# A change to a kernel

A Trainium2 kernel in raw Bass. Each change is traced through the code before it is run; then its result is given, and at the end why.

## The inputs

From the reference program:

~~~python
D_MODEL = 1024
BATCH = 1
SEQ = 1024
DEPTH = 1
ATTN_HEADS = 16
ATTN_KV_HEADS = 4
ATTN_HEAD_DIM = 64
ATTN_GROUPS = ATTN_HEADS // ATTN_KV_HEADS
ATTN_WIDTH = ATTN_HEADS * ATTN_HEAD_DIM
ATTN_KV_WIDTH = ATTN_KV_HEADS * ATTN_HEAD_DIM
WINDOW = 128
ATTN_BLOCK = 128
MLSTM_HEADS = 8
MLSTM_QK_DIM = 64
MLSTM_V_DIM = 128
MLSTM_QK_WIDTH = MLSTM_HEADS * MLSTM_QK_DIM
MLSTM_V_WIDTH = MLSTM_HEADS * MLSTM_V_DIM
MLSTM_CHUNK = 64
CONV_WIDTH = 4
FORGET_BIAS_LO = 3.0
FORGET_BIAS_HI = 6.0
M_INIT = -1e30
RMS_EPS = 1e-6
SPLIT_SIZES = (ATTN_WIDTH, ATTN_KV_WIDTH, ATTN_KV_WIDTH, ATTN_WIDTH,
               MLSTM_QK_WIDTH, MLSTM_QK_WIDTH, MLSTM_V_WIDTH, MLSTM_HEADS, MLSTM_HEADS,
               MLSTM_V_WIDTH, MLSTM_V_WIDTH, D_MODEL, D_MODEL)
SPLIT_IDX = tuple(sum(SPLIT_SIZES[:i + 1]) for i in range(len(SPLIT_SIZES) - 1))
PROJ_WIDTH = sum(SPLIT_SIZES)
F_GATE_OFFSET = sum(SPLIT_SIZES[:8])
kernel_name = 'hybrid_swa_sink_mlstm_gated_merge'
def setup_inputs(seed: int = 0) -> dict:
    key = jax.random.key(seed)
    ks = jax.random.split(key, 12)
    nrm = jax.random.normal
    x = nrm(ks[0], (BATCH, SEQ, D_MODEL), jnp.float32)
    norm_w = 1.0 + 0.02 * nrm(ks[1], (DEPTH, D_MODEL), jnp.float32)
    w_in = nrm(ks[2], (DEPTH, D_MODEL, PROJ_WIDTH), jnp.float32) * (D_MODEL ** -0.5)
    b_in = 0.01 * nrm(ks[3], (DEPTH, PROJ_WIDTH), jnp.float32)
    b_in = b_in.at[:, F_GATE_OFFSET:F_GATE_OFFSET + MLSTM_HEADS].add(
        jnp.linspace(FORGET_BIAS_LO, FORGET_BIAS_HI, MLSTM_HEADS, dtype=jnp.float32))
    attn_sinks = 0.5 * nrm(ks[4], (DEPTH, ATTN_HEADS), jnp.float32)
    conv_w = nrm(ks[5], (DEPTH, CONV_WIDTH, 2 * MLSTM_QK_WIDTH), jnp.float32) * (CONV_WIDTH ** -0.5)
    conv_b = 0.01 * nrm(ks[6], (DEPTH, 2 * MLSTM_QK_WIDTH), jnp.float32)
    mlstm_norm_w = 1.0 + 0.02 * nrm(ks[7], (DEPTH, MLSTM_V_WIDTH), jnp.float32)
    w_branch_attn = nrm(ks[8], (DEPTH, ATTN_WIDTH, D_MODEL), jnp.float32) * (ATTN_WIDTH ** -0.5)
    w_branch_mlstm = nrm(ks[9], (DEPTH, MLSTM_V_WIDTH, D_MODEL), jnp.float32) * (MLSTM_V_WIDTH ** -0.5)
    w_out = nrm(ks[10], (DEPTH, D_MODEL, D_MODEL), jnp.float32) * (D_MODEL ** -0.5)
    final_norm_w = 1.0 + 0.02 * nrm(ks[11], (D_MODEL,), jnp.float32)
    return {'x': x, 'norm_w': norm_w, 'w_in': w_in, 'b_in': b_in, 'attn_sinks': attn_sinks,
            'conv_w': conv_w, 'conv_b': conv_b, 'mlstm_norm_w': mlstm_norm_w,
            'w_branch_attn': w_branch_attn, 'w_branch_mlstm': w_branch_mlstm,
            'w_out': w_out, 'final_norm_w': final_norm_w}
def setup_inputs(seed=0):
    import zlib
    import numpy as np
    out = dict(_drawn_inputs(seed))
    spreads = {}
    factors = {'norm_w': 6.757,
     'attn_sinks': 200.0,
     'conv_b': 64.0,
     'mlstm_norm_w': 110.849,
     'final_norm_w': 22.621}
    for name, (base, spread) in spreads.items():
        noise = np.random.default_rng([zlib.crc32(name.encode()), seed]).standard_normal(out[name].shape)
        drawn = base * np.exp(spread * noise) if base else spread * noise
        out[name] = __import__('jax').numpy.asarray(drawn.astype(out[name].dtype))
    for name, factor in factors.items():
        out[name] = (out[name] * factor).astype(out[name].dtype)
    return out
~~~

## The kernel

This version passes the check below. Parts that the changes do not touch are left out, as marked.

~~~python
import concourse.bass as bass
from concourse import mybir
from contextlib import ExitStack
F32 = mybir.dt.float32
F32R = mybir.dt.float32r
BF16 = mybir.dt.bfloat16
I8 = mybir.dt.int8
ALU = mybir.AluOpType
ACT = mybir.ActivationFunctionType
AXX = mybir.AxisListType.X
ds = bass.ds
P = 128
D = 1024
T = 1024
KT = D // P
NB = T // P
HEADS, KV, HD = 16, 4, 64
GR = HEADS // KV
MH, MK, MV = 8, 64, 128
PAIRS = MH // 2
EPS = 1e-6
NEG = -1e30
BANK = 512
Q0, K0, V0, Z0 = 0, 1024, 1280, 1536
MQ0, MK0, MV0, MI0, MF0, MO0, MZ0, GA0, GM0 = 2560, 3072, 3584, 4608, 4616, 4624, 5648, 6672, 7696
R_Q, R_K, R_V, R_Z, R_MQ, R_MK, R_MV, R_O, R_MZ, R_GA, R_GM = 0, 8, 10, 12, 20, 24, 28, 36, 44, 52, 60
R_NORM, R_MNORM, R_CONVW, R_CONVB, ROWS = 68, 76, 84, 116, 124
S1, S2, S3, S4, S5 = 0, 5, 29, 37, 77
S6 = 85
GATES = 1
TERMS = 3
MMS = 2 * KT * TERMS
COPIED = 5
def slot(t):
    return t % 2
def until(eng, sem, value):
    if isinstance(value, int) and value <= 0:
        return
    eng.wait_ge(sem, value)
def later(i):
    return not (isinstance(i, int) and i == 0)
def looped(eng, count, body):
    body(0)
    with eng.Fori(1, count) as i:
        body(i)
def build(nc, x, norm_w, w_in, b_in, sinks, conv_w, conv_b, mnorm_w, wba, wbm, w_out, fnorm_w, out):
    ctx = ExitStack()
    with ctx:
        def sb(name, shape, dt=F32, stack=None):
            return (stack or ctx).enter_context(nc.sbuf_tensor(name, shape, dt))
        def sem(name):
            return ctx.enter_context(nc.semaphore(name))
        hT_hi = sb("hT_hi", [P, KT, T], F32R)
        hT_lo = sb("hT_lo", [P, KT, T], F32R)
        w_raw = sb("w_raw", [P, 2, KT, P])
        w_hi = [sb(f"w_hi{s}", [P, KT, P], F32R) for s in range(2)]
        w_lo = [sb(f"w_lo{s}", [P, KT, P], F32R) for s in range(2)]
        ev = [sb(f"ev{s}", [P, T]) for s in range(2)]
        ident = sb("ident", [P, P])
        ident_b = sb("ident_b", [P, P], BF16)
        par = sb("par", [P, ROWS])
        par_half = sb("par_half", [P, ROWS])
        from_prev = sb("from_prev", [P, P], I8)
        cur_T = sb("cur_T", [P, P])
        prev_T = sb("prev_T", [P, P])
        causal = sb("causal", [P, P], BF16)
        ones_r = sb("ones_r", [40, P], F32R)
        head_col = sb("head_col", [40, MH])
        pair_mask = sb("pair_mask", [MH, PAIRS, NB])
        decay_rows = sb("decay_rows", [MH, PAIRS, NB])
        decay_tab = sb("decay_tab", [P, PAIRS, NB])
        gate_bias = sb("gate_bias", [40, 1])
        sink_tab = sb("sink_tab", [P, HEADS])
        zero_col = sb("zero_col", [P, 1])
        neg_col = sb("neg_col", [P, 1])
# ... lines 76 to 90 left out
        def aliased(groups):
            made = []
            for g in groups:
                with ExitStack() as st:
                    made.append([sb(*a, stack=st) for a in g])
            return made
# ... lines 97 to 99 left out
        ctx.enter_context(nc.sbuf_tensor("hold_gates", [P, 5, 2 * P], F32))
        (xs,), gt, (U,), (wo_hi,) = aliased([
            [("xs", [P, NB, T])],
            [(f"gt{i}", [P, T]) for i in range(7)] + [("gt_r", [P, T], F32R)],
            [("U", [P, KT, T])],
            [("wo_hi", [P, KT, T], F32R)]])
        ctx.enter_context(nc.sbuf_tensor("hold_u", [P, KT, T], F32))
        att, (u_hi, u_lo), ml, (merged, wo_lo, th1), (_, wo_raw) = aliased([
            [("k_dup", [P, KV, T]), ("v_tok", [P, NB, KV * HD]), ("k_hi", [P, T], F32R), ("k_lo", [P, T], F32R), ("v_head", [P, NB, HD]),
             ("q_split", [P, GR, T], F32R), ("silu_z", [P, 2, T]),
             ("probs0", [P, GR, P]), ("probs1", [P, GR, P]), ("pT_cur", [P, GR, P]), ("pT_prev", [P, GR, P])],
            [("u_hi", [P, KT, T], F32R), ("u_lo", [P, KT, T], F32R)],
            [("raw_q", [P, T + 3]), ("raw_k", [P, T + 3]), ("mq_pad", [P, 2, T]), ("mk_T", [P, T]),
             ("v1", [P, NB, 2, MV + 1]), ("h_tok", [P, NB, 2, MV + 1]), ("gates", [P, 2, T]), ("z_buf", [P, T]),
             ("tanh_buf", [P, T]), ("dmat", [P, 2, P]), ("s_T", [P, 2, P]), ("inter", [P, 2, MV + 1]),
             ("k_w", [P, 2, MK]), ("state", [P, MV + 1]), ("c_heads", [40, 2, T], F32R), ("junk", [P, MV])],
            [("merged", [P, KT, T]), ("wo_lo", [P, KT, T], F32R), ("th1", [P, T])],
            [("under_merged", [P, KT, T]), ("wo_raw", [P, KT, T])]])
        k_dup, v_tok, k_hi, k_lo, v_head, q_split, silu_z, probs0, probs1, pT_cur, pT_prev = att
        probs = [probs0, probs1]
        param_rows = pT_prev[:, 0, :]
        ones8 = pT_cur[0:MH, 0, :]
        parity_sel = pT_cur[0:MH, 1, :]
        (raw_q, raw_k, mq_pad, mk_T, v1, h_tok, gates, z_buf, tanh_buf, dmat, s_T, inter, k_w, state,
         c_heads, junk) = ml
        g_i, g_f, g_t1, g_t2, g_t3, g_t4, g_t5 = gt[:7]
        c_hi = gt[7]
        ps = ctx.enter_context(nc.psum_tensor("ps", [P, 8, BANK], F32))
        BANKS = [[0, 2, 4, 5, 6, 7, 1, 3], [4, 5, 1, 3, 6, 7, 4, 5]]
        FRESH = 6
        X = [4, 5, 6, 7]
        def dense_ps(t):
            return ps[:, 2 * slot(t):2 * slot(t) + 2, :].rearrange("p b n -> p (b n)")
        scr_a = nc.dram_tensor("branch_a_scratch", [KT, P, T], F32).ap()
        scr_g = nc.dram_tensor("tanh_gm_scratch", [KT, P, T], F32).ap()
        params_in = sem("params_in")
        bias_in = sem("bias_in")
        x_in = [sem(f"x_in{t}") for t in range(NB)]
        gate_slot_clear = sem("gate_slot_clear")
        w_in_sem = [sem(f"w_landed{s}") for s in range(2)]
        w_split = sem("w_split")
# ... lines 141 to 191 left out
        m_decay = sem("m_decay")
# ... lines 193 to 195 left out
        m_state = sem("m_state")
# ... lines 197 to 242 left out
        def _(sp):
# ... lines 244 to 260 left out
            def weights(t0, tiles):
                cols = [c if isinstance(c, int) else sp.snap(c) for _, _, c in tiles]
                need = [n if isinstance(n, int) else sp.snap(n) for n in (t0 + j - 1 for j, _, _ in tiles)]
                for (j, src, _), c, n in zip(tiles, cols, need):
                    until(sp, w_split, n)
                    sp.sem_inc(sp_passed, 1)
                    s = slot(S2 + j)
                    sp.dma_start(w_raw[:, s], src[:, :, ds(c, P)]).then_inc(w_in_sem[s], 16)
# ... lines 269 to 283 left out
            def branch_m_step(i):
# ... lines 285 to 292 left out
                for j in range(2):
                    if later(i):
                        sp.wait_ge(wo_split, used[j])
                    sp.wait_ge(gm_out[j], stored)
                    sp.dma_start(th_gm[j][:], scr_g[ds(rows[j], 1)].rearrange("a p n -> p (a n)")).then_inc(th_in[j], 16)
                    row = ds(rows[j], 1)
                    sp.dma_start(merged[:, row, :], scr_a[row].rearrange("a p n -> p a n")).then_inc(merged_in[j], 16)
# ... lines 300 to 336 left out
        def _(pool):
            gate_raw = w_raw[:, slot(GATES), :, 0:P // 2]
            nc.gpsimd.memset(sumsq[:], 0.0)
            nc.gpsimd.memset(gate_raw, 0.0).then_inc(gate_slot_clear, 1)
            def triangle(dst, inside, outside, base, free_step, chan):
                nc.gpsimd.memset(dst, inside)
                pool.drain()
                nc.gpsimd.affine_select(out=dst, in_=dst, compare_op=ALU.is_ge, fill=outside, base=base,
                                        pattern=[[free_step, P]], channel_multiplier=chan)
            nc.gpsimd.memset(ident[:], 0.0)
            nc.gpsimd.memset(zero_col[:], 0.0)
            nc.gpsimd.memset(neg_col[:], NEG)
            pool.drain()
            nc.gpsimd.affine_select(out=ident[:], in_=ident[:], compare_op=ALU.not_equal, fill=1.0, base=0,
                                    pattern=[[-1, P]], channel_multiplier=1)
            triangle(from_prev[:], 1.0, 0.0, -1, 1, -1)
            triangle(cur_T[:], 1.0, 0.0, 0, 1, -1)
            triangle(prev_T[:], 1.0, 0.0, -1, -1, 1)
            triangle(causal[:], 0.0, NEG, 0, 1, -1)
            nc.gpsimd.tensor_copy(ident_b[:], ident[:])
            nc.gpsimd.memset(ones_r[:].bitcast(F32), 1.0)
            nc.gpsimd.memset(ones8, 1.0)
            nc.gpsimd.memset(head_col[:], 0.0)
            nc.gpsimd.memset(parity_sel, 0.0)
            nc.gpsimd.memset(pair_mask[:], 1.0)
            pool.drain()
            for first in (0, 32):
                nc.gpsimd.affine_select(out=head_col[:], in_=head_col[:], compare_op=ALU.not_equal, fill=1.0,
                                        base=-first, pattern=[[-1, MH]], channel_multiplier=1)
# ... lines 366 to 376 left out
            def split(src, hi, lo):
                nc.gpsimd.tensor_tensor(hi, src, zero_col[:].to_broadcast(list(src.shape)), ALU.add)
                pool.drain()
                nc.gpsimd.tensor_tensor(lo, src, hi.bitcast(F32), ALU.subtract).then_inc(w_split, 1)
            def landed(t):
                return 16 * (t // 2 + 1) + (16 if t >= GATES and slot(t) == slot(GATES) else 0)
            def flat(a):
                return a.rearrange("p k n -> p (k n)")
            def split_tiles(first, i, per):
                for j in range(per):
                    s, t = slot(first + j), first + per * i + j
                    pool.wait_ge(w_in_sem[s], landed(first + j) + 8 * per * i)
                    until(pool, tile_done, t - 1)
                    if isinstance(t, int) and t == GATES:
                        split(gate_raw, w_hi[s][:, :, 0:P // 2], w_hi[s][:, :, P // 2:P])
                    else:
                        split(flat(w_raw[:, s]), flat(w_hi[s][:]), flat(w_lo[s][:]))
# ... lines 394 to 400 left out
        def _(pe):
            def dense(t, s, lo, hi, rhs_hi=hT_hi, rhs_lo=hT_lo, gate=None, halves=False, half_way=None):
                for m in range(lo, hi):
# ... lines 404 to 414 left out
                    if half_way is not None and m == MMS // 2 - 1:
                        mm.then_inc(half_way, 1)
                if hi == MMS:
                    mm.then_inc(tile_done, 1)
            gate_from = 0
            pe.wait_ge(consts_made, 1)
            pe.wait_ge(params_in, 16 * 6)
            nc.tensor.transpose(ps[:, X[3], 0:ROWS], param_rows[0:ROWS, :], ident[0:ROWS, 0:ROWS]).then_inc(params_T, 1)
            def turn(t, k):
                banks = BANKS[t // 4]
                mm = nc.tensor.transpose(ps[:, banks[k], (t % 4) * P:(t % 4 + 1) * P],
                                         xs[:, t, k * P:(k + 1) * P], ident[:])
                if t % 4 == 3:
                    mm.then_inc(x_turned, 1)
            def turn_tile(t, features):
                pe.wait_ge(x_norm, t + 1)
                table = BANKS[0].index(X[3])
                for k in [k for k in range(features) if t or k != table]:
                    turn(t, k)
                if t == 0:
                    pe.wait_ge(params_ready, 1)
                    turn(t, table)
            for t in range(4):
                turn_tile(t, KT)
            def gate_tile(b, lo, hi):
                if b == 0 and lo == 0:
                    pe.wait_ge(w_split, GATES + 1)
                for m in range(lo, hi):
                    mm = nc.tensor.matmul(ps[:, 2 * slot(GATES) + b, :], w_hi[slot(GATES)][:, m // 2, :],
                                          (hT_hi, hT_lo)[m % 2][:, m // 2, b * BANK:(b + 1) * BANK],
                                          start=(m == 0), stop=(m == 2 * KT - 1))
                if b == 1 and hi == 2 * KT:
                    mm.then_inc(tile_done, 1)
            dense(0, 0, 0, MMS // 2, gate=hT_lo_ready)
            gate_tile(0, 0, 6)
# ... lines 450 to 465 left out
            def turn_gates():
                pe.wait_ge(g_exp, 1)
                pe.wait_ge(v_ready, 2)
                for c in range(NB):
                    nc.tensor.transpose(ps[:, X[c // 4], (c % 4) * P:(c % 4 + 1) * P],
                                        g_t4[:, c * P:(c + 1) * P], ident[:])
                nc.tensor.matmul(ps[:, X[2], 0:PAIRS * NB], parity_sel,
                                 decay_rows[:].rearrange("h a b -> h (a b)"), start=True, stop=True)\
                    .then_inc(g_turned, 1)
            def turn_attention_v(n):
                pe.wait_ge(tile_out, 4 + n)
                for c in range(NB):
                    mm = nc.tensor.transpose(ps[:, X[2 * n + c // 4], (c % 4) * P:(c % 4 + 1) * P],
                                             ev[1 - n][:, c * P:(c + 1) * P], ident[:])
                mm.then_inc(v_turned, 1)
            turn_attention_v(0)
            def scores(n):
                first = max(n - 1, 0)
                for h in range(GR):
                    o = ps[:, X[h // 2], (h % 2) * 2 * P + (P if n == 0 else 0):(h % 2 + 1) * 2 * P]
                    for part in (k_hi, k_lo):
                        mm = nc.tensor.matmul(o, q_split[:, h, n * P:(n + 1) * P], part[:, first * P:(n + 1) * P],
                                              start=(part is k_hi), stop=(part is k_lo))
                return mm
            def attention_step(g):
# ... lines 491 to 499 left out
                def more(hi):
                    lo = done[0]
                    for j in range(4):
                        a, b = max(lo, j * MMS), min(hi, (j + 1) * MMS)
                        if a < b:
                            dense(t0 + 2 + j, slot(S2 + j), a - j * MMS, b - j * MMS)
                    done[0] = hi
                more(lead)
                for n in range(NB + 2):
# ... lines 509 to 520 left out
                    if n >= 2:
# ... lines 522 to 527 left out
                        for r in range(2):
                            o = ps[64 * r:64 * r + 64, X[3], 0:2 * P]
                            mm = nc.tensor.matmul(o, v_head[:, m, :], pT_cur[:, r:GR:2, :], start=True, stop=(m == 0))
                            if m:
                                mm = nc.tensor.matmul(o, v_head[:, m - 1, :], pT_prev[:, r:GR:2, :], start=False, stop=True)
                        mm.then_inc(pv_done, 1)
                    if 1 <= n <= NB:
                        pe.wait_ge(probs_ready, NB * g + n)
                        for h in range(GR):
                            mm = nc.tensor.transpose(ps[:, X[2], h * P:(h + 1) * P], probs[(n - 1) % 2][:, h, :], ident[:])
                        mm.then_inc(probs_turned, 1)
                    if n <= NB:
                        more(lead + (4 * MMS - lead - tail) * (n + 1) // (NB + 1))
# ... lines 541 to 544 left out
            def branch_a_step(i):
                for j in range(2):
                    dense(S3 + j + 2 * i, slot(S3 + j), 0, MMS, u_hi, u_lo, gate=u_split if j == 0 else None)
            looped(pe, KT // 2, branch_a_step)
            def mlstm_step(p):
# ... lines 550 to 553 left out
                def more(hi):
                    lo = done[0]
                    for j in range(6):
                        a, b = max(lo, j * MMS), min(hi, (j + 1) * MMS)
                        if a < b:
                            dense(t0 + 4 + j, slot(S4 + j), a - j * MMS, b - j * MMS, half_way=h_half_used if j == 5 else None)
                    done[0] = hi
                def turn_v(j):
                    pe.wait_ge(tile_out, t0 + 3 + j)
                    for c in range(NB):
                        mm = nc.tensor.transpose(ps[:, X[2 * j + c // 4], (c % 4) * P:(c % 4 + 1) * P],
                                                 ev[j][:, c * P:(c + 1) * P], ident[:])
                    mm.then_inc(m_v_turned, 1)
                if later(p):
                    pe.wait_ge(u_ready, KV + p)
# ... lines 569 to 574 left out
                pe.wait_ge(m_v_ready, 2 * (p + 1))
                each = (5 * MMS - 24) // (2 * NB)
                for c in range(NB):
                    tok = slice(c * P, (c + 1) * P)
                    if c:
                        pe.wait_ge(m_inter, 7 * p + c - 1) if c > 1 else None
                        pe.wait_ge(m_decay, 8 * p + c)
                        pe.wait_ge(m_state, 8 * p + c)
                    nc.tensor.matmul(ps[:, X[0], 0:2 * P], ones_r[:], c_heads[:, :, tok], start=True, stop=False)
                    nc.tensor.matmul(ps[:, X[0], 0:2 * P], ident_b[:],
                                     causal[:].unsqueeze(1).to_broadcast([P, 2, P]), start=False, stop=True)
                    nc.tensor.matmul(ps[:, X[1], 0:2 * P], mk_T[:, tok], mq_pad[:, :, tok], start=True, stop=True)
                    mm = nc.tensor.transpose(ps[:, X[1], 2 * P:3 * P], mk_T[:, tok], ident[:])
                    if c:
                        for j in range(2):
                            mm = nc.tensor.matmul(ps[:, X[3], j * (MV + 1):(j + 1) * (MV + 1)], mq_pad[:, j, tok],
                                                  state[:], start=True, stop=True)
                    mm.then_inc(m_scores, 1)
                    more(24 + each * (2 * c + 1))
                    pe.wait_ge(m_sT, 8 * p + c + 1)
                    for j in range(2):
                        mm = nc.tensor.matmul(ps[:, X[2], j * (MV + 1):(j + 1) * (MV + 1)], s_T[:, j, :], v1[:, c, j, :],
                                              start=True, stop=True)
                    if c < NB - 1:
                        for j in range(2):
                            mm = nc.tensor.matmul(ps[64 * j:64 * j + 64, X[2], 2 * (MV + 1):3 * (MV + 1)], k_w[:, j, :],
                                                  v1[:, c, j, :], start=True, stop=True)
                    mm.then_inc(m_prod, 1)
                    more(24 + each * (2 * c + 2))
                more(6 * MMS - 14)
                pe.wait_ge(m_h, p + 1)
                for j in range(2):
                    for c in range(NB):
                        mm = nc.tensor.transpose(ps[:, X[2 * j + c // 4], (c % 4) * P:(c % 4 + 1) * P],
                                                 h_tok[:, c, j, 0:MV], ident[:])
                mm.then_inc(m_h_turned, 1)
                more(6 * MMS)
            looped(pe, PAIRS, mlstm_step)
            gate_from = KT
            def branch_m_step(i):
                dense(S5 + 2 * i, 1, 0, MMS, gate=u_split, halves=True)
                dense(S5 + 1 + 2 * i, 0, 0, MMS)
            looped(pe, KT // 2, branch_m_step)
            pe.wait_ge(wo_split, KT)
            def out_step(i):
                for j in range(2):
# ... lines 621 to 629 left out
                    for b in range(2):
                        o = ps[:, 2 * s + b, :]
                        part = slice(b * BANK, (b + 1) * BANK)
                        for lo, hi in orders:
# ... lines 634 to 640 left out
                            for k in range(lo, hi):
                                mm = nc.tensor.matmul(o, mt_lo[j][:, k, :], wo_hi[:, k, part], start=False, stop=(k == KT - 1))
                        mm.then_inc(half_done if b == 0 else tile_done, 1)
            looped(pe, NB // 2, out_step)
        @block.scalar
        def _(act):
            A = nc.scalar.activation
            def squares_of(t):
                act.wait_ge(x_in[t], 16)
                act.drain()
                A(ev[0][:], xs[:, t, :], ACT.Square, accum_out=sumsq[:, t:t + 1]).then_inc(x_sumsq, 1)
            def root(t):
                act.wait_ge(x_var, t + 1)
                A(rstd[:, t:t + 1], rstd[:, t:t + 1], ACT.Sqrt).then_inc(x_root, 1)
            def squares_and_roots(half):
                for t in range(4 * half, 4 * half + 4):
                    squares_of(t)
                    if t % 4:
                        root(t - 1)
                    if t == 2:
                        act.wait_ge(params_T, 1)
                        A(par[:], ps[:, X[3], 0:ROWS], ACT.Copy)
                        A(par_half[:], ps[:, X[3], 0:ROWS], ACT.Copy, scale=0.5).then_inc(params_ready, 1)
                root(4 * half + 3)
            def high_parts(half):
                for k in range(KT):
                    act.wait_ge(x_turned, KT * half + k + 1)
                    A(hT_hi[:, k, half * BANK:(half + 1) * BANK], ps[:, BANKS[half][k], :], ACT.Copy,
                      scale=par[:, R_NORM + k:R_NORM + k + 1]).then_inc(hT_hi_ready, 1)
# ... lines 670 to 674 left out
            def k_tile(t):
                act.wait_ge(tile_done, t + 1)
                for half in range(2):
                    for r in range(2):
                        ins = A(k_dup[64 * r:64 * r + 64, t + half, :], dense_ps(t)[64 * half:64 * half + 64, :],
                                ACT.Identity, bias=par[64 * half:64 * half + 64, R_K + t // 2:R_K + t // 2 + 1])
                ins.then_inc(tile_out, 1)
# ... lines 682 to 706 left out
            def gate_tables():
                act.wait_ge(g_turned, 1)
                for b in range(2):
                    for c in range(4):
                        A(gate_T[:, 4 * b + c],
                          ps[:, X[b], c * P:(c + 1) * P].rearrange("p (q h) -> p q h", h=32)[:, :, 0:MH], ACT.Copy)
                A(decay_tab[:].rearrange("p a b -> p (a b)"), ps[:, X[2], 0:PAIRS * NB], ACT.Copy).then_inc(g_ready, 1)
            def ga_tile(g, j):
                act.wait_ge(tile_done, S2 + 5 + j + 6 * g)
                act.wait_ge(z_used, 2 * g + j + 1)
                A(ev[j][:], dense_ps(S2 + j), ACT.Tanh, scale=0.5, bias=par_half[:, ds(R_GA + j + 2 * g, 1)])\
                    .then_inc(tile_out, 1)
                act.drain()
                act.dma_start(scr_a[ds(2 * g + j, 1)].rearrange("a p n -> p (a n)"), ev[j][:]).then_inc(ga_out[j], 16)
            def attention_step(g):
# ... lines 722 to 734 left out
                def z_tile(j):
                    act.wait_ge(tile_done, t0 + 3 + j)
                    if later(g):
                        act.wait_ge(u_ready, g)
                        act.wait_ge(ga_out[j], 16 * g)
                    else:
                        act.wait_ge(v_turned, 2)
                    A(silu_z[:, j, :], dense_ps(S2 + j), ACT.Identity, bias=par[:, ds(R_Z + j + 2 * g, 1)]).then_inc(tile_out, 1)
                def tanh_z(j):
                    act.drain()
                    A(ev[j][:], silu_z[:, j, :], ACT.Tanh, scale=0.5).then_inc(z_tanh, 1)
                for n in range(NB + 2):
                    if n < NB:
                        pr = probs[n % 2]
                        act.wait_ge(scores_done, NB * g + n + 1)
                        if n >= 2:
                            act.wait_ge(probs_turned, NB * g + n - 1)
                        A(pr[:], both_blocks[:, :, 1, :], ACT.Copy).then_inc(cur_copied, 1)
                        act.wait_ge(max_ready, NB * g + n + 1)
                        for h in range(GR):
# ... lines 755 to 757 left out
                    if 2 <= n < COPIED + 2:
                        m = n - 2
                        act.wait_ge(pv_done, NB * g + m + 1)
                        A(U[:, ds(2 * g, 2), m * P:(m + 1) * P], ps[:, X[3], 0:2 * P].rearrange("p (j n) -> p j n", j=2),
                          ACT.Copy).then_inc(attn_ready, 1)
                    if n in (2, 5):
                        z_tile(n // 3)
# ... lines 765 to 769 left out
            for k in range(KT):
                if k % 2 == 0:
                    act.wait_ge(u_ready, k // 2 + 1)
                A(u_hi[:, k, :], U[:, k, :], ACT.Copy).then_inc(u_hi_ready, 1)
            ga_tile(KV - 1, 1)
            def branch_a_step(i):
                for j in range(2):
                    if later(i):
                        act.wait_ge(branch_a_out[j], 16 * i)
                    else:
                        act.wait_ge(ga_out[j], 16 * KV)
                    act.dma_start(ev[j][:], scr_a[ds(2 * i + j, 1)].rearrange("a p n -> p (a n)")).then_inc(ga_in[j], 16)
                for j in range(2):
                    act.wait_ge(branch_a, 2 * i + j + 1)
                    act.sem_inc(tile_out, 1)
                    act.dma_start(scr_a[ds(2 * i + j, 1)].rearrange("a p n -> p (a n)"), ev[j][:])\
                        .then_inc(branch_a_out[j], 16)
            looped(act, KT // 2, branch_a_step)
            def gm_tile(p, j):
                act.wait_ge(tile_done, S4 + 9 + j + 10 * p)
                act.wait_ge(m_v_turned, 2 * p + 1 + j)
                A(ev[j][:], dense_ps(S4 + j), ACT.Tanh, scale=0.5,
                  bias=par_half[:, ds(R_GM + j + 2 * p, 1)]).then_inc(tile_out, 1)
                act.drain()
                act.dma_start(scr_g[ds(2 * p + j, 1)].rearrange("a p n -> p (a n)"), ev[j][:]).then_inc(gm_out[j], 16)
            def mlstm_step(p):
# ... lines 796 to 802 left out
                if later(p):
                    act.wait_ge(mz_used, 2 * p)
                A(tanh_buf[:], z_buf[:], ACT.Tanh, scale=0.5).then_inc(m_tanh, 1)
                def v_tile(j):
                    act.wait_ge(tile_done, t0 + 3 + j)
                    if not later(p):
                        act.wait_ge(branch_a_out[j], 16 * (KT // 2))
                    else:
                        act.wait_ge(gm_out[j], 16 * p)
                    A(ev[j][:], dense_ps(S4 + j), ACT.Identity, bias=par[:, ds(R_MV + j + 2 * p, 1)]).then_inc(tile_out, 1)
                v_tile(0)
                act.wait_ge(m_conv, 2 * p + 2)
                act.wait_ge(m_qk, 2 * p + 1)
                A(tanh_buf[:], mk_T[:], ACT.Tanh, scale=0.5).then_inc(m_tanh, 1)
                v_tile(1)
                def o_tile(j):
                    act.wait_ge(tile_done, t0 + 5 + j)
                    if later(p):
                        act.wait_ge(u_ready, KV + p)
                    A(gates[:, j, :], dense_ps(S4 + j), ACT.Tanh, scale=0.5,
                      bias=par_half[:, ds(R_O + j + 2 * p, 1)]).then_inc(tile_out, 1)
                def z_tile(j):
                    act.wait_ge(tile_done, t0 + 7 + j)
                    if j == 0:
                        act.wait_ge(m_qk, 2 * p + 2)
                    else:
                        act.wait_ge(mz_used, 2 * p + 1)
                    A(z_buf[:], dense_ps(S4 + j), ACT.Identity, bias=par[:, ds(R_MZ + j + 2 * p, 1)]).then_inc(tile_out, 1)
                    act.drain()
                    A(tanh_buf[:], z_buf[:], ACT.Tanh, scale=0.5).then_inc(mz_tanh, 1)
                def sum_squares(c):
                    act.drain()
                    act.wait_ge(m_den, 8 * p + c + 1)
                    for j in range(2):
                        if j:
                            act.drain()
                        ins = A(junk[:], h_tok[:, c, j, 0:MV], ACT.Square, scale=den_inv[:, c, j:j + 1],
                                accum_out=sumsq[:, 2 * c + j:2 * c + j + 1])
                    return ins
                for c in range(NB):
                    act.wait_ge(m_scores, 8 * p + c + 1)
                    if c >= 1:
                        act.wait_ge(m_sT, 8 * p + c)
                    for j in range(2):
                        ins = A(dmat[:, j, :], ps[:, X[0], j * P:(j + 1) * P], ACT.Exp, bias=tok_gate[:, c, 0, j:j + 1])
                    ins.then_inc(m_decay, 1)
                    if c:
                        act.wait_ge(m_state, 8 * p + c)
                        for j in range(2):
                            ins = A(inter[:, j, :], ps[:, X[3], j * (MV + 1):(j + 1) * (MV + 1)], ACT.Copy,
                                    scale=tok_gate[:, c, 1, j:j + 1])
                        ins.then_inc(m_inter, 1)
                        sum_squares(c - 1)
                    if c == 1:
                        o_tile(0)
                    if c == 3:
                        o_tile(1)
                    if c == 5:
                        z_tile(0)
# ... lines 862 to 868 left out
            for half in range(2):
# ... lines 870 to 874 left out
                for k in range(KT):
                    if half == 0 and k % 2 == 0:
                        act.wait_ge(u_ready, KV + k // 2 + 1)
                    A(hT_hi[:, k, part], U[:, k, part], ACT.Copy).then_inc(u_hi_ready, 1)
            gm_tile(PAIRS - 1, 1)
            act.wait_ge(u_split, 3 * KT)
            def branch_m_step(i):
                for j in range(2):
# ... lines 883 to 887 left out
                    row = ds(2 * i + j, 1)
                    A(wo_hi[:, row, :], wo_raw[:, row, :], ACT.Copy).then_inc(wo_hi_ready, 1)
                    if last:
                        act.wait_ge(merged_ready, KT - 1)
                        act.wait_ge(tile_done, S6 - 1)
                        A(mt_hi[0][:, 0:KT - 1, :], merged[:, 0:KT - 1, 0:P], ACT.Copy).then_inc(mt_hi_ready, 1)
            branch_m_step(0)
            with act.Fori(1, KT // 2 - 1) as i:
                branch_m_step(i)
            branch_m_step(KT // 2 - 1)
            act.wait_ge(merged_ready, KT)
            A(mt_hi[0][:, KT - 1:KT, :], merged[:, KT - 1:KT, 0:P], ACT.Copy).then_inc(mt_hi_ready, 1)
            act.wait_ge(tile_done, S6)
            def token_tile(n, j):
                A(mt_hi[j], merged[:, :, ds(P * n, P)], ACT.Copy).then_inc(mt_hi_ready, 1)
            token_tile(1, 1)
            act.wait_ge(branch_m, KT)
# ... lines 905 to 924 left out
        def _(dve):
            V = nc.vector
            def variance(t):
                dve.wait_ge(x_sumsq, t + 1)
                V.tensor_scalar(rstd[:, t:t + 1], sumsq[:, t:t + 1], 1.0 / D, EPS, ALU.mult, ALU.add).then_inc(x_var, 1)
            def normalised(t):
                dve.wait_ge(x_root, t + 1)
                V.reciprocal(rstd[:, t:t + 1], rstd[:, t:t + 1])
                dve.drain()
                V.tensor_scalar(xs[:, t, :], xs[:, t, :], rstd[:, t:t + 1], None, ALU.mult).then_inc(x_norm, 1)
# ... lines 935 to 949 left out
            V.tensor_tensor(i_, i_, dense_ps(GATES)[64:72, :], ALU.add)
            V.tensor_tensor(f_, f_, dense_ps(GATES)[96:104, :], ALU.add).then_inc(g_sum, 1)
            dve.drain()
            dve.wait_ge(g_log, 1)
# ... lines 954 to 981 left out
            def attention_step(g):
# ... lines 983 to 989 left out
                for h in range(GR):
# ... lines 991 to 993 left out
                    V.scalar_tensor_tensor(q_split[64:128, h, :], dense_ps(S2 + j)[rows, :], par[rows, ds(R_Q + j + 2 * g, 1)],
                                           q_split[0:64, h, :].bitcast(F32), ALU.add, ALU.subtract).then_inc(q_split_ready, 1)
                def combine(n):
                    pr = probs[n % 2]
# ... lines 998 to 1013 left out
                def normalise(n):
                    pr = probs[n % 2]
                    dve.wait_ge(exp_ready, NB * g + n + 1)
                    V.tensor_tensor(row_inv[:], row_sum[:], sink_exp[:], ALU.add)
                    dve.drain()
                    V.tensor_scalar(row_inv[:], row_inv[:], 2.0, None, ALU.mult)
                    dve.drain()
                    V.reciprocal(row_inv[:], row_inv[:])
                    dve.drain()
                    V.tensor_tensor(pr[:], pr[:], row_inv[:].unsqueeze(2).to_broadcast([P, GR, P]), ALU.mult)\
                        .then_inc(probs_ready, 1)
                def select(n):
                    dve.wait_ge(probs_turned, NB * g + n + 1)
                    if n:
                        dve.wait_ge(pv_done, NB * g + n)
                    src = ps[:, X[2], :].rearrange("p (h n) -> p h n", n=P)
                    ins = V.tensor_tensor(pT_cur[:], src, cur_T[:].unsqueeze(1).to_broadcast([P, GR, P]), ALU.mult)
                    if n:
                        ins = V.tensor_tensor(pT_prev[:], src, prev_T[:].unsqueeze(1).to_broadcast([P, GR, P]), ALU.mult)
                    ins.then_inc(pT_ready, 1)
                def silu(j):
                    dve.wait_ge(z_tanh, 2 * g + j + 1)
                    V.scalar_tensor_tensor(silu_z[:, j, :], ev[j][:], 1.0, silu_z[:, j, :], ALU.add, ALU.mult)\
                        .then_inc(z_used, 1)
# ... lines 1038 to 1065 left out
            def branch_a_step(i):
                for j in range(2):
                    dve.wait_ge(ga_in[j], 16 * (i + 1))
                    dve.wait_ge(tile_done, S3 + 1 + j + 2 * i)
                    V.scalar_tensor_tensor(ev[j][:], ev[j][:], 1.0, dense_ps(S3 + j), ALU.add, ALU.mult)\
                        .then_inc(branch_a, 1)
            looped(dve, KT // 2, branch_a_step)
            dve.wait_ge(tile_done, S4)
            V.memset(v1[:, :, :, MV:MV + 1], 1.0)
            for raw in (raw_q, raw_k):
                V.memset(raw[:, 0:3], 0.0)
            for r in range(2):
                V.memset(mq_pad[64 * (1 - r):64 * (1 - r) + 64, r, :], 0.0)
            def mlstm_step(p):
                t0 = S4 + 10 * p
                dve.drain()
                dve.wait_ge(tile_out, t0 + 1)
                V.tensor_copy(tok_gate[:], gate_T[:, :, :, ds(2 * p, 2)])
                V.tensor_copy(pair_decay[:], decay_tab[:, ds(p, 1), :].rearrange("p a c -> p (a c)"))
                V.tensor_copy(pair_norm[:], par[:, ds(R_MNORM + 2 * p, 2)])
                for j in range(2):
                    V.tensor_scalar(c_heads[:, j, :], c_split[:], head_col[:, ds(2 * p + j, 1)], None, ALU.mult)
# ... lines 1088 to 1090 left out
                for j, (raw, dst) in enumerate(((raw_q, z_buf), (raw_k, mk_T))):
                    dve.wait_ge(tile_out, t0 + 1 + j)
                    tap = lambda n: par[:, ds(R_CONVW + 8 * n + 4 * j + p, 1)]
                    V.tensor_scalar(dst[:], raw[:, 3:T + 3], tap(3), par[:, ds(R_CONVB + 4 * j + p, 1)], ALU.mult, ALU.add)
                    for n in range(3):
                        dve.drain()
                        ins = V.scalar_tensor_tensor(dst[:], raw[:, n:T + n], tap(n), dst[:], ALU.mult, ALU.add)
                    ins.then_inc(m_conv, 1)
                    dve.wait_ge(m_tanh, 2 * p + j + 1)
                    if j == 0:
                        for r in range(2):
                            rows = slice(64 * r, 64 * r + 64)
                            ins = V.scalar_tensor_tensor(mq_pad[rows, r, :], tanh_buf[rows, :], 1.0, z_buf[rows, :],
                                                         ALU.add, ALU.mult)
                    else:
                        ins = V.scalar_tensor_tensor(mk_T[:], tanh_buf[:], 1.0, mk_T[:], ALU.add, ALU.mult)
                    ins.then_inc(m_qk, 1)
                for j in range(2):
                    dve.wait_ge(m_v_turned, 2 * p + j + 1)
                    for b in range(2):
                        ins = V.tensor_copy(v1[:, 4 * b:4 * b + 4, j, 0:MV],
                                            ps[:, X[2 * j + b], :].rearrange("p (c n) -> p c n", n=P))
                    ins.then_inc(m_v_ready, 1)
                def z_part(j):
                    dve.wait_ge(mz_tanh, 2 * p + j + 1)
                    V.scalar_tensor_tensor(gates[:, j, :], gates[:, j, :], 1.0, z_buf[:], ALU.add, ALU.mult)
                    dve.drain()
                    V.scalar_tensor_tensor(gates[:, j, :], tanh_buf[:], 1.0, gates[:, j, :], ALU.add, ALU.mult)\
                        .then_inc(mz_used, 1)
                for c in range(NB):
                    dve.wait_ge(m_decay, 8 * p + c + 1)
                    for j in range(2):
                        V.scalar_tensor_tensor(s_T[:, j, :], ps[:, X[1], j * P:(j + 1) * P], 0.25 * MK ** -0.5,
                                               dmat[:, j, :], ALU.mult, ALU.mult)
                    for j in range(2):
                        ins = V.tensor_scalar(k_w[:, j, :], ps[:, X[1], 2 * P + MK * j:2 * P + MK * (j + 1)],
                                              tok_gate[:, c, 2, j:j + 1], 0.5, ALU.mult, ALU.mult)
                    ins.then_inc(m_sT, 1)
                    dve.wait_ge(m_prod, 8 * p + c + 1)
                    num = ps[:, X[2], 0:2 * (MV + 1)]
                    h_c = h_tok[:, c].rearrange("p j n -> p (j n)")
                    new = ps[:, X[2], 2 * (MV + 1):3 * (MV + 1)]
                    if c == 0:
                        V.tensor_copy(h_c, num)
                        V.tensor_copy(state[:], new).then_inc(m_state, 1)
                    else:
                        if c < NB - 1:
                            V.scalar_tensor_tensor(state[:], state[:], pair_decay[:, c:c + 1], new, ALU.mult, ALU.add)
                        dve.wait_ge(m_inter, 7 * p + c)
                        V.tensor_tensor(h_c, num, inter[:].rearrange("p j n -> p (j n)"), ALU.add).then_inc(m_state, 1)
                    dve.drain()
                    d = h_tok[:, c, :, MV]
# ... lines 1143 to 1150 left out
                dve.wait_ge(m_sumsq, p + 1)
                V.tensor_scalar(rstd[:], sumsq[:], 1.0 / MV, EPS, ALU.mult, ALU.add).then_inc(m_var, 1)
                dve.wait_ge(m_root, p + 1)
                V.reciprocal(rstd[:], rstd[:])
# ... lines 1155 to 1157 left out
                hv = h_tok[:].rearrange("p c j n -> p (c j) n")[:, :, 0:MV]
                V.tensor_tensor(hv, hv, rstd[:].unsqueeze(2).to_broadcast([P, 2 * NB, MV]), ALU.mult).then_inc(m_h, 1)
                dve.wait_ge(m_h_turned, p + 1)
                for j in range(2):
# ... lines 1162 to 1179 left out
                    def split_wo():
                        dve.wait_ge(wo_hi_ready, 2 * i + j + 1)
                        V.tensor_tensor(wo_lo[:, row, :], wo_raw[:, row, :], wo_hi[:, row, :].bitcast(F32), ALU.subtract)\
                            .then_inc(wo_split, 1)
# ... lines 1184 to 1214 left out
            def token_tile(n, j):
                dve.wait_ge(mt_hi_ready, n + 2)
                V.tensor_tensor(mt_lo[j], merged[:, :, ds(P * n, P)], mt_hi[j].bitcast(F32), ALU.subtract).then_inc(mt_ready, 1)
# ... lines 1218 to 1250 left out
def kernel(x, norm_w, w_in, b_in, attn_sinks, conv_w, conv_b, mlstm_norm_w, w_branch_attn, w_branch_mlstm,
# ... lines 1252 to 1255 left out
    ins = {"x": x[0], "norm_w": norm_w[0], "w_in": w_in[0], "b_in": b_in[0], "attn_sinks": attn_sinks[0],
           "conv_w": conv_w[0], "conv_b": conv_b[0], "mlstm_norm_w": mlstm_norm_w[0],
           "w_branch_attn": w_branch_attn[0], "w_branch_mlstm": w_branch_mlstm[0], "w_out": w_out[0],
           "final_norm_w": final_norm_w}
    nc = bacc.Bacc("TRN2", target_bir_lowering=False, num_devices=1)
    arrays, args = {}, []
    for name, a in ins.items():
        a = np.ascontiguousarray(a)
        arrays[f"in_{name}"] = a
        args.append(nc.dram_tensor(f"in_{name}", a.shape, mybir.dt.from_np(a.dtype), kind="ExternalInput").ap())
    args.append(nc.dram_tensor("out", (T, D), F32, kind="ExternalOutput").ap())
# ... lines 1267 to 1270 left out
~~~

## The check

Each version is built for the chip and then run in the instruction-level simulator with its race detector on. The run must end, and the outputs must be finite and agree with the reference within bounds. A version can fail by a data race, a semaphore race, a deadlock, NaN or inf, wrong values, a read of memory that it has not written, or a refusal by the build. The simulator fills memory that was never written with NaN and refuses most reads of bytes that still belong to an earlier tile.

## Change 1, to the kernel above

~~~diff
--- before.py
+++ after.py
@@ -57,13 +57,14 @@
         w_lo = [sb(f"w_lo{s}", [P, KT, P], F32R) for s in range(2)]
         ev = [sb(f"ev{s}", [P, T]) for s in range(2)]
         ident = sb("ident", [P, P])
-        ident_b = sb("ident_b", [P, P], BF16)
+        ident_r = sb("ident_r", [P, P], F32R)
         par = sb("par", [P, ROWS])
         par_half = sb("par_half", [P, ROWS])
         from_prev = sb("from_prev", [P, P], I8)
         cur_T = sb("cur_T", [P, P])
         prev_T = sb("prev_T", [P, P])
-        causal = sb("causal", [P, P], BF16)
+        causal = sb("causal", [P, P], F32R)
+        causal_f = sb("causal_f", [P, P])
         ones_r = sb("ones_r", [40, P], F32R)
         head_col = sb("head_col", [40, MH])
         pair_mask = sb("pair_mask", [MH, PAIRS, NB])
@@ -109,7 +110,7 @@
              ("q_split", [P, GR, T], F32R), ("silu_z", [P, 2, T]),
              ("probs0", [P, GR, P]), ("probs1", [P, GR, P]), ("pT_cur", [P, GR, P]), ("pT_prev", [P, GR, P])],
             [("u_hi", [P, KT, T], F32R), ("u_lo", [P, KT, T], F32R)],
-            [("raw_q", [P, T + 3]), ("raw_k", [P, T + 3]), ("mq_pad", [P, 2, T]), ("mk_T", [P, T]),
+            [("raw_q", [P, T + 3]), ("raw_k", [P, T + 3]), ("mq_T", [P, T]), ("mk_T", [P, T]),
              ("v1", [P, NB, 2, MV + 1]), ("h_tok", [P, NB, 2, MV + 1]), ("gates", [P, 2, T]), ("z_buf", [P, T]),
              ("tanh_buf", [P, T]), ("dmat", [P, 2, P]), ("s_T", [P, 2, P]), ("inter", [P, 2, MV + 1]),
              ("k_w", [P, 2, MK]), ("state", [P, MV + 1]), ("c_heads", [40, 2, T], F32R), ("junk", [P, MV])],
@@ -120,7 +121,7 @@
         param_rows = pT_prev[:, 0, :]
         ones8 = pT_cur[0:MH, 0, :]
         parity_sel = pT_cur[0:MH, 1, :]
-        (raw_q, raw_k, mq_pad, mk_T, v1, h_tok, gates, z_buf, tanh_buf, dmat, s_T, inter, k_w, state,
+        (raw_q, raw_k, mq_T, mk_T, v1, h_tok, gates, z_buf, tanh_buf, dmat, s_T, inter, k_w, state,
          c_heads, junk) = ml
         g_i, g_f, g_t1, g_t2, g_t3, g_t4, g_t5 = gt[:7]
         c_hi = gt[7]
@@ -128,6 +129,8 @@
         BANKS = [[0, 2, 4, 5, 6, 7, 1, 3], [4, 5, 1, 3, 6, 7, 4, 5]]
         FRESH = 6
         X = [4, 5, 6, 7]
+        qk_ps = [ps[:, X[1], 0:P], ps[:, X[3], 0:P]]
+        inter_ps = [ps[:, X[1], 2 * P:2 * P + MV + 1], ps[:, X[3], P:P + MV + 1]]
         def dense_ps(t):
             return ps[:, 2 * slot(t):2 * slot(t) + 2, :].rearrange("p b n -> p (b n)")
         scr_a = nc.dram_tensor("branch_a_scratch", [KT, P, T], F32).ap()
@@ -352,8 +355,10 @@
             triangle(from_prev[:], 1.0, 0.0, -1, 1, -1)
             triangle(cur_T[:], 1.0, 0.0, 0, 1, -1)
             triangle(prev_T[:], 1.0, 0.0, -1, -1, 1)
-            triangle(causal[:], 0.0, NEG, 0, 1, -1)
-            nc.gpsimd.tensor_copy(ident_b[:], ident[:])
+            triangle(causal_f[:], 0.0, NEG, 0, 1, -1)
+            pool.drain()
+            nc.gpsimd.tensor_copy(causal[:], causal_f[:])
+            nc.gpsimd.tensor_copy(ident_r[:], ident[:])
             nc.gpsimd.memset(ones_r[:].bitcast(F32), 1.0)
             nc.gpsimd.memset(ones8, 1.0)
             nc.gpsimd.memset(head_col[:], 0.0)
@@ -581,14 +586,16 @@
                         pe.wait_ge(m_decay, 8 * p + c)
                         pe.wait_ge(m_state, 8 * p + c)
                     nc.tensor.matmul(ps[:, X[0], 0:2 * P], ones_r[:], c_heads[:, :, tok], start=True, stop=False)
-                    nc.tensor.matmul(ps[:, X[0], 0:2 * P], ident_b[:],
+                    nc.tensor.matmul(ps[:, X[0], 0:2 * P], ident_r[:],
                                      causal[:].unsqueeze(1).to_broadcast([P, 2, P]), start=False, stop=True)
-                    nc.tensor.matmul(ps[:, X[1], 0:2 * P], mk_T[:, tok], mq_pad[:, :, tok], start=True, stop=True)
-                    mm = nc.tensor.transpose(ps[:, X[1], 2 * P:3 * P], mk_T[:, tok], ident[:])
+                    for j in range(2):
+                        rows = slice(64 * j, 64 * j + 64)
+                        nc.tensor.matmul(qk_ps[j], mk_T[rows, tok], mq_T[rows, tok], start=True, stop=True)
                     if c:
                         for j in range(2):
-                            mm = nc.tensor.matmul(ps[:, X[3], j * (MV + 1):(j + 1) * (MV + 1)], mq_pad[:, j, tok],
-                                                  state[:], start=True, stop=True)
+                            rows = slice(64 * j, 64 * j + 64)
+                            nc.tensor.matmul(inter_ps[j], mq_T[rows, tok], state[rows, :], start=True, stop=True)
+                    mm = nc.tensor.transpose(ps[:, X[1], P:2 * P], mk_T[:, tok], ident[:])
                     mm.then_inc(m_scores, 1)
                     more(24 + each * (2 * c + 1))
                     pe.wait_ge(m_sT, 8 * p + c + 1)
@@ -849,7 +856,7 @@
                     if c:
                         act.wait_ge(m_state, 8 * p + c)
                         for j in range(2):
-                            ins = A(inter[:, j, :], ps[:, X[3], j * (MV + 1):(j + 1) * (MV + 1)], ACT.Copy,
+                            ins = A(inter[:, j, :], inter_ps[j], ACT.Copy,
                                     scale=tok_gate[:, c, 1, j:j + 1])
                         ins.then_inc(m_inter, 1)
                         sum_squares(c - 1)
@@ -1074,8 +1081,6 @@
             V.memset(v1[:, :, :, MV:MV + 1], 1.0)
             for raw in (raw_q, raw_k):
                 V.memset(raw[:, 0:3], 0.0)
-            for r in range(2):
-                V.memset(mq_pad[64 * (1 - r):64 * (1 - r) + 64, r, :], 0.0)
             def mlstm_step(p):
                 t0 = S4 + 10 * p
                 dve.drain()
@@ -1098,10 +1103,7 @@
                     ins.then_inc(m_conv, 1)
                     dve.wait_ge(m_tanh, 2 * p + j + 1)
                     if j == 0:
-                        for r in range(2):
-                            rows = slice(64 * r, 64 * r + 64)
-                            ins = V.scalar_tensor_tensor(mq_pad[rows, r, :], tanh_buf[rows, :], 1.0, z_buf[rows, :],
-                                                         ALU.add, ALU.mult)
+                        ins = V.scalar_tensor_tensor(mq_T[:], tanh_buf[:], 1.0, z_buf[:], ALU.add, ALU.mult)
                     else:
                         ins = V.scalar_tensor_tensor(mk_T[:], tanh_buf[:], 1.0, mk_T[:], ALU.add, ALU.mult)
                     ins.then_inc(m_qk, 1)
@@ -1120,10 +1122,10 @@
                 for c in range(NB):
                     dve.wait_ge(m_decay, 8 * p + c + 1)
                     for j in range(2):
-                        V.scalar_tensor_tensor(s_T[:, j, :], ps[:, X[1], j * P:(j + 1) * P], 0.25 * MK ** -0.5,
+                        V.scalar_tensor_tensor(s_T[:, j, :], qk_ps[j], 0.25 * MK ** -0.5,
                                                dmat[:, j, :], ALU.mult, ALU.mult)
                     for j in range(2):
-                        ins = V.tensor_scalar(k_w[:, j, :], ps[:, X[1], 2 * P + MK * j:2 * P + MK * (j + 1)],
+                        ins = V.tensor_scalar(k_w[:, j, :], ps[:, X[1], P + MK * j:P + MK * (j + 1)],
                                               tok_gate[:, c, 2, j:j + 1], 0.5, ALU.mult, ALU.mult)
                     ins.then_inc(m_sT, 1)
                     dve.wait_ge(m_prod, 8 * p + c + 1)
~~~

### Trace

1. The diff, hunk by hunk.
- Constants: `ident_b` (BF16) becomes `ident_r` (F32R), `causal` becomes F32R, and `causal_f` (F32) is new.
- `ml` group: `mq_pad [P, 2, T]` becomes `mq_T [P, T]`, so later members move down 4096 bytes.
- PSUM views: `qk_ps` is bank `X[1]`=5 columns 0:128 and bank `X[3]`=7 columns 0:128. `inter_ps` is bank 5 columns 256:385 and bank 7 columns 128:257.
- Pool: the triangle goes to `causal_f`, then a drain, then copies to `causal` and `ident_r`.
- PE, `mlstm_step`: F32R mask matmul, two K=64 score matmuls, two K=64 state matmuls, then the transpose to bank 5 columns 128:256, which carries `m_scores`.
- ACT: `inter` is read from `inter_ps[j]`.
- DVE: the `mq_pad` memsets go, one full-height op writes `mq_T`, `s_T` reads `qk_ps[j]`, and `k_w` reads bank 5 from column 128.

2. Constants. Does `causal` have its bytes before PE reads them? `triangle` ends in an undrained `affine_select`; the added `pool.drain()` precedes `tensor_copy(causal[:], causal_f[:])`. `ident` was selected before the triangles, each with its own drain. A later drain follows the `pair_mask` memset, and PE starts with `pe.wait_ge(consts_made, 1)`. The line that increments `consts_made` is left out. Both copies write F32R, as the kernel's Pool `split` does. The mask product is -1e30 times one plus zeros, finite, and `Exp` of it is zero.

3. Space. The fixed part grows by 256+256+512 = 1024 bytes. In the last alias set, `merged`+`wo_lo`+`th1` take 32768+32768+4096 = 69632 bytes, and `ml` was about 66212, so shrinking `ml` saves nothing at the peak. The printed large items are hT 65536, weights 24576, ev 8192, `hold_gates` 5120, `hold_u` 32768 and the 69632: 205824. Printed small constants add about 4172, giving 209996, and the change gives 211020 against about 212992. Lines 76 to 90 allocate more and are left out, so no total can be formed.

4. Aliasing. Does the shift bring a moved buffer under an early writer? `mk_T` moves to 12352, `v1` to 16448, `h_tok` to 24704 and `gates` to 32960. The first `merged` rows are bytes 0 to 8191, still under `raw_q` and `raw_k`. `wo_raw` row 0 starts at 32768, over `h_tok`'s tail and `gates` both before and after. `th1` at 65536 now overlaps no `ml` member. On entry, DVE does `dve.wait_ge(tile_done, S4)`, after every branch-a matmul has read `u_hi` and `u_lo`. The waits in lines 285 to 292 are left out, but the printed lines show no new overlap class.

5. Arithmetic of `mq_T`. Previously rows 64r to 64r+63 of plane r held head r and the rest zero. A K=128 product with zero rows equals the K=64 product over `rows`. `state` rows 64j belong to head j, since the update writes `ps[64 * j:64 * j + 64, X[2], ...]`. The removed memsets carried no wait, and `m_qk` still rises once per j, to 2p+2. `mq_T` is fully written before the unchanged `m_qk` increment.

6. Operand legality on PE. Both operands of each K=64 matmul start at partition 0 or 64 and outputs start at partition 0. The widths of 128 and 129 stay inside a bank: 385 and 257 columns of 512. Different row tiles of one tiling mode must not write one bank and 32-partition quadrant at once: j=0 writes only bank 5 and j=1 only bank 7. The transpose into bank 5 spans all rows, so it shares the row group of the j=0 writes rather than running beside them as a separate row tile.

7. Written bits. `inter_ps[0]` starts with `start=True` in the bank holding the scores. That clears bits and leaves data; no score accumulates again. All products here are single matmuls, and the transpose only overwrites. The values DVE later reads survive.

8. PE overwriting banks 5 and 7 while readers remain. At p=0, c=0 bank 7 is now written. Its earlier contents come from `turn_v(1)`, drained by DVE, and `pe.wait_ge(m_v_ready, 2 * (p + 1))` comes first. At c=1, PE has already passed `m_sT` >= 1. At c=4 it needs `m_inter` >= 3, `m_decay` >= 4 and `m_state` >= 4, and had `m_sT` >= 4 in trip 3. At c=7 it needs `m_inter` >= 6 and had `m_sT` >= 7. Inter c=7 is read before DVE's `m_inter` >= 7 wait, which precedes `m_h`, and the final transposes wait `m_h`. No PE write meets a reader.

9. ACT against DVE in one bank, p=0, c=1. ACT reads bank 4 into `dmat` and `ins.then_inc(m_decay, 1)` brings it to 2. It then does `act.wait_ge(m_state, 8 * p + c)`, value 1. PE had already waited for `m_state` >= 1 before the matmuls that raised `m_scores` to 2, so this passes at once. ACT next reads `inter_ps[0]` in bank 5 and `inter_ps[1]` in bank 7, all partitions.
Meanwhile DVE passes `dve.wait_ge(m_decay, 8 * p + c + 1)` at 2, and reads `qk_ps[0]` in bank 5, `qk_ps[1]` in bank 7, then `k_w`'s source in bank 5.

10. Does anything order these? DVE waits on `m_inter` only after `m_prod`, later than `s_T` and `k_w`. ACT waits on `m_sT` only for the previous trip: `act.wait_ge(m_sT, 8 * p + c)` is 1 here, while this trip's value is 2. Neither engine waits for the other between `m_decay` and the bank reads. The same `m_decay` increment releases both, so they overlap on every trip c=1 to 7 of every pair.
The bytes are disjoint and both sides read. The Trainium skill's PSUM page states that any two different engines on one bank and quadrant collide, ScalarE reads against VectorE reads and disjoint columns included, with wrong data as the result. Before the change ACT read bank 7 for `inter` and DVE read bank 5, so this overlap did not exist.

11. Remaining counts. `m_scores` still rises once per trip and sits on the last matmul; PE matmuls complete in program order, so it covers the two row-tiled products. `m_inter` keeps 7 per pair. No new wait exists, so no cycle appears.

12. Weighing. The dataflow, values and counts hold. The fault found is the unordered ACT and DVE access to banks 5 and 7, first at p=0, c=1, on practically every schedule. The doubt is whether the check counts two reads as a bank conflict; if it does not, the version should pass. The forecast is a PSUM bank conflict.

Verdict before the run: it fails with a data race (chance of passing: 42 in 100).

### Result

The version failed with a data race.

~~~text
PsumBankConflict: PSUM bank conflict (core 0): DVE READ(ps) and the earlier Activation READ(ps) both use PSUM bank 5, partitions 0-31, and nothing orders them: the earlier instruction is Activation instruction #362 and engine DVE is only synchronized with Activation instructions through #361.
Prior Instruction I-4869 : ACT Activation wait:S[m_state]>=1 out=[dt.float32@inter_set:[[258, 128], [1, 129]]] in=[dt.float32@ps_set+2816:[[4096, 128], [1, 129]], 0, dt.float32@tok_gate_set+10:[[64, 128], [1, 1]], 0] func=ActivationFunctionType.Copy 
Current Instruction I-6154 : DVE TensorScalarPtr wait:S[m_decay]>=2 out=[dt.float32@s_T_set:[[256, 128], [1, 128]]] in=[dt.float32@ps_set+2560:[[4096, 128], [1, 128]], 0.03125, dt.float32@dmat_set:[[256, 128], [1, 128]]] op0=AluOpType.mult reverse0=False op1=AluOpType.mult reverse1=False apply_transpose=False is_tensor_scalar_addr=False is_scalar_tensor_tensor=True is_tensor_tensor_scan=False negate_second_output=False 
~~~

## Trying a fix

Step 10 found this: ACT #362 is the `inter` read of `inter_ps[0]` (bank 5, columns 256:385), and the DVE read at `m_decay`>=2 is `qk_ps[0]` at p=0, c=1. DVE must wait for this trip's `m_inter` before touching banks 5 and 7; that also covers `k_w`.

~~~diff
--- before.py
+++ after.py
@@ -1122,4 +1122,6 @@
                 for c in range(NB):
                     dve.wait_ge(m_decay, 8 * p + c + 1)
+                    if c:
+                        dve.wait_ge(m_inter, 7 * p + c)
                     for j in range(2):
                         V.scalar_tensor_tensor(s_T[:, j, :], qk_ps[j], 0.25 * MK ** -0.5,
~~~

ACT raises `m_inter` after both bank reads, so DVE now follows them; ACT's next reads wait for `m_sT`. No cycle arises: between `m_decay` and `m_inter` ACT needs only `m_state` from DVE's previous trip. Counts and space stay the same. The remaining risk is a hidden fault in the later trips or in the shifted `ml` buffers, above all where `wo_raw` and `merged` alias them, since the loading waits are left out. Chance of passing: 85 in 100.

The patched version passed the check.

The run confirms that waiting for this trip's `m_inter` clears the conflict and that no deadlock or second fault followed; the patched version was not run on a chip. It cures the fault, keeping the whole change. It gives up the overlap of ACT's `inter` reads with DVE's `s_T` and `k_w` work. The wait precedes the bank 7 reads as well, which no message named. The later `m_inter` wait in the trip is now redundant.

## Why change 1 failed

The rule that decides the case is that of the message and of the Trainium skill's PSUM page: two engines on one bank and one 32-partition quadrant need an order, whatever the columns and even where both only read. Before the change separate banks protected these lines, 7 for `inter` and 5 for DVE, so no wait was needed.

A run on a chip could go wrong too, where the reads overlap in time: the page measures ScalarE-read against VectorE-read on one bank and quadrant as `PSUM_COLLISION`, with readers mostly getting wrong data (this kernel not run).

The trace in hindsight. The forecast before the run was right. Steps 9 and 10 decided it, naming bank 5, p=0, c=1 and the missing `m_inter`/`m_sT` order.

Step 4 is false in "over `h_tok`'s tail and `gates` both before and after": before the change `gates` began at byte 37056, so `wo_raw` row 0 (32768 to 36863) lay in `h_tok` alone.

Step 10 is false in "The same `m_decay` increment releases both": ACT makes that increment and waits on `m_state`; only DVE is released by it. For the same reason "Neither engine waits for the other between `m_decay` and the bank reads" is too strong: ACT waits there on DVE's `m_state`, but only for the previous trip, which does not order this trip's reads.

Step 12's doubt is settled: the checker counts two reads as a conflict. Steps 2, 3 and 4 met left-out lines and said so; the patched version keeps those parts of the change and passes. The bank 7 pair that the trace named was likely real, unnamed by the message; the patch's wait orders it too.

To carry over. When PSUM outputs are moved between banks, list for each bank which engines read or write it and check that waits order any two different engines' accesses to one 32-partition quadrant, even where both only read and the columns are disjoint.
